# A change to a kernel

A Trainium2 kernel in raw Bass. Each change is traced through the code before it is run; then its result is given, and at the end why.

## The inputs

From the reference program:

~~~python
D_MODEL = 2048
BATCH = 1
SEQ = 1024
DEPTH = 1
DEC_BATCH = 8
DEC_SEQ = 4
PAST_LEN = 512
PAGE_SIZE = 128
D_MIX = D_MODEL
D_ATT = D_MIX // 2
D_SSM = D_MIX // 4
D_MEM = D_MIX - D_ATT - D_SSM
HEAD_DIM = 128
N_HEADS = D_ATT // HEAD_DIM
N_KV_HEADS = 2
GQA = N_HEADS // N_KV_HEADS
N_IDX_HEADS = 16
IDX_DIM = 64
MAX_TOPK = 256
Q_BLOCK = 128
SSM_GROUP = 16
N_SSM_GROUPS = D_SSM // SSM_GROUP
SSM_STATE = 64
N_MEM = 256
N_MEM_HEADS = 4
MEM_HEAD_DIM = D_MEM // N_MEM_HEADS
EPS = 1e-6
SPLITS = (D_ATT, N_KV_HEADS * HEAD_DIM, N_KV_HEADS * HEAD_DIM, D_ATT, N_IDX_HEADS * IDX_DIM, IDX_DIM, N_IDX_HEADS, D_SSM, D_SSM, D_MEM, D_MEM)
D_IN = D_ATT * 2 + N_KV_HEADS * HEAD_DIM * 2 + N_IDX_HEADS * IDX_DIM + IDX_DIM + N_IDX_HEADS + D_SSM * 2 + D_MEM * 2
kernel_name = 'hymba_dsa_s5_memory_decoder_step'
~~~

The reference program's inputs, by name, type and shape:

~~~text
x_prompt: float32 [1, 1024, 2048]
x_sample: float32 [8, 4, 2048]
mem_prompt: float32 [1, 256, 2048]
cache_k: float32 [1, 40, 128, 2, 128]
cache_v: float32 [1, 40, 128, 2, 128]
cache_kidx: float32 [1, 40, 128, 64]
cache_mem_k: float32 [1, 8, 256, 4, 128]
cache_mem_v: float32 [1, 8, 256, 4, 128]
state_ssm_re: float32 [1, 8, 32, 64]
state_ssm_im: float32 [1, 8, 32, 64]
page_table: int32 [8, 4]
g_norm: float32 [1, 2048]
w_in: float32 [1, 2048, 5712]
g_mem: float32 [1, 2048]
w_mem_kv: float32 [1, 2048, 1024]
lam_re: float32 [1, 32, 64]
lam_im: float32 [1, 32, 64]
log_dt: float32 [1, 32]
b_re: float32 [1, 32, 64, 16]
b_im: float32 [1, 32, 64, 16]
c_re: float32 [1, 32, 16, 64]
c_im: float32 [1, 32, 16, 64]
d_skip: float32 [1, 32, 16]
w_glu: float32 [1, 512, 1024]
w_out: float32 [1, 2048, 2048]
g_final: float32 [2048]
~~~

## The kernel

This version passes the check below. Parts that the changes do not touch are left out, as marked.

~~~python
import math
from contextlib import ExitStack
import numpy as np
import concourse.bass as bass
from concourse import mybir
F32 = mybir.dt.float32
F16 = mybir.dt.float16
BF16 = mybir.dt.bfloat16
I32 = mybir.dt.int32
ALU = mybir.AluOpType
ACT = mybir.ActivationFunctionType
AX_X = mybir.AxisListType.X
P = 128
D_MODEL, SEQ, DEC_BATCH, DEC_SEQ, PAST_LEN, PAGE = 2048, 1024, 8, 4, 512, 128
HEAD_DIM, N_HEADS, N_KV, GQA = 128, 8, 2, 4
N_IDX, IDX_DIM = 16, 64
GROUPS, GROUP, STATE = 32, 16, 64
# ... lines 18 to 22 left out
KT = D_MODEL // P
NS = DEC_BATCH * DEC_SEQ
TOK = SEQ + NS
QT = SEQ // P
PIECES = [(TOK // 3 * n, TOK // 3) for n in range(3)]
THIRDS = [(0, 384), (384, 384), (768, 256 + NS)]
LATE = (TOK - TOPK) // 2
LATE_PIECES = [(TOPK + LATE * n, LATE) for n in range(2)]
QI_CHUNKS = range(1, 9)
OFF_Q, OFF_K, OFF_V, OFF_GA = 0, 1024, 1280, 1536
OFF_QI, OFF_KI, OFF_U, OFF_GS, OFF_QM, OFF_GM = 2560, 3584, 3664, 4176, 4688, 5200
KIWI = IDX_DIM + N_IDX
SLAB = 256
CHUNK = 128
ROOT_H = 256.0
# ... lines 38 to 43 stand in the diff
KEPT = [OFF_Q + SLAB * s for s in range(6)] + [OFF_QM, OFF_QM + SLAB]
GATE = [OFF_GA + SLAB * s for s in range(4)] + [OFF_GS, OFF_GS + SLAB, OFF_GM, OFF_GM + SLAB]
LOOP_SLABS = [c for s in range(0, 8, 2) for c in (KEPT[s], GATE[s], KEPT[s + 1], GATE[s + 1])]
def stored(col):
    for n, c in enumerate(LOOP_SLABS):
        if c <= col < c + SLAB:
            return 2 * n + (col - c) // P
    raise ValueError(col)
_pieces = [OFF_QI + SLAB * s for s in range(4)] + [OFF_U + SLAB * s for s in range(2)] + LOOP_SLABS
# ... lines 53 to 59 stand in the diff
    src = io["w_in"][0].rearrange("(k p) n -> p k n", p=P)[:, :, col:col + w]
    eng.dma_start(wb[:, c % 2, :, 0:w], src).then_inc(w_loaded[c % 2], 16)
TILES = 16
KEYS_BEFORE = [0, 0, 64, 64, 64, 64, 64, 16]
VALUES_BEFORE = 16
PER = TILES // BATCHES
POW = SPAN + 1
INVALID, PAD, REPLACED, CUT, FAR = -2e38, -2.2e38, -3e38, -2.5e38, -1e30
IDX_TILES = list(range(TOPK // P, QT))
IDX_OFF = {t: P * sum(x + 1 for x in IDX_TILES if x < t) for t in IDX_TILES}
IDX_COLS = P * sum(x + 1 for x in IDX_TILES)
# ... lines 71 to 78 left out
    def __init__(self, eng, sem, base=0):
        self.eng, self.sem, self.base, self.n = eng, sem, base, 0
# ... lines 81 to 88 left out
def build_program(nc, io):
    top = ExitStack()
    def sb_in(ctx, name, shape, dt=F32):
        return ctx.enter_context(nc.sbuf_tensor(name, shape, dt))
    def sem(name):
        return top.enter_context(nc.semaphore(name))
    with top:
        dve_chain, pool_chain = Link(None, sem("dve_chain")), Link(None, sem("pool_chain"))
        ps = top.enter_context(nc.psum_tensor("ps", [P, 8, 512], F32))
        z_dram = nc.dram_tensor("z_scratch", (len(LOOP_SLABS) * 2, P, TOK), F32, kind="Internal").ap()
        u_dram = nc.dram_tensor("u_scratch", (D_SSM, TOK), F32, kind="Internal").ap()
        r_dram = nc.dram_tensor("inv_scratch", (N_KV * QT, P, GQA), F32, kind="Internal").ap()
        y_dram = nc.dram_tensor("y_scratch", (D_SSM, TOK), F32, kind="Internal").ap()
        k_dram = nc.dram_tensor("kern_scratch", (GROUPS, GROUP, SPAN * GROUP), F32, kind="Internal").ap()
        ident = sb_in(top, "ident", [P, P])
        wis = sb_in(top, "wis", [P, QT + 1, N_IDX])
        cmin = sb_in(top, "cmin", [P, P])
        score = sb_in(top, "score", [P, IDX_COLS])
        ones = sb_in(top, "ones", [P, P])
# ... lines 108 to 113 stand in the diff
            h_unit = sb_in(mid, "h_unit", [P, 1])
            par = sb_in(mid, "par", [P, 5, TILES])
            bbar = sb_in(mid, "bbar", [P, 2, TILES, GROUP])
            cT = sb_in(mid, "cT", [P, 2, TILES, GROUP])
            dsk = sb_in(mid, "dsk", [P, BATCHES, 2])
# ... lines 119 to 121 left out
            lam = sb_in(mid, "lam", [P, 3, TILES])
            bnat = sb_in(mid, "bnat", [P, 2, TILES, GROUP])
            pw = sb_in(mid, "pw", [P, 10])
            wb = sb_in(mid, "wb", [P, 2, KT, CHUNK])
            w16 = sb_in(mid, "w16", [P, 2, 2, KT, CHUNK], F16)
# ... lines 127 to 129 left out
            w_loaded = [sem(f"w_loaded{b}") for b in range(2)]
            w_summed, w_sized, unit_ready, w_high, w_split, act_link = (
# ... lines 132 to 137 stand in the diff
        late = ExitStack()
        with late:
            y_room = sb_in(late, "y_room", [P, (QT + 1) * D_MODEL])
            mixT = y_room[:, 0:KT * TOK].rearrange("p (k n) -> p k n", k=KT)
# ... lines 142 to 144 left out
            w_first = top.enter_context(nc.semaphore("w_first"))
            with ExitStack() as heads:
                kT = sb_in(heads, "kT", [P, N_KV, TOK])
                pages = sb_in(heads, "pages", [1, DEC_BATCH * (PAST_LEN // PAGE)], I32)
# ... lines 149 to 160 left out
                with ExitStack() as by_token:
                    kv_tok = sb_in(by_token, "kv_tok", [P, QT + 1, 2 * N_KV * HEAD_DIM])
# ... lines 163 to 168 stand in the diff
            block_f(nc, io, locals(), sem, sb_in)
def parameter_rooms(v):
    room = v["k_room"]
    return (room[0:TILES, 0:3 * P].rearrange("p (a n) -> p a n", a=3), room[:, 3 * P:5 * P].rearrange("p (a n) -> p a n", a=2),
            room[:, 5 * P:13 * P].rearrange("p (n j a s) -> p n j a s", n=2, j=BATCHES, a=2))
def block_a(nc, io, v, sem, sb_in):
    ident, cmin, h16, h_unit = (v[n] for n in ("ident", "cmin", "h16", "h_unit"))
    cT, dsk, ident16, h0, ps = (v[n] for n in ("cT", "dsk", "ident16", "h0", "ps"))
    lam, bnat, pw = (v[n] for n in ("lam", "bnat", "pw"))
    own = ExitStack()
    with own:
# ... lines 180 to 184 left out
        w16, wb, size, unit, qk_unit = (v[n] for n in ("w16", "wb", "size", "unit", "qk_unit"))
# ... lines 186 to 198 left out
        absolute = v["k_room"][:, 13 * P:15 * P].bitcast(BF16).rearrange("p (k n) -> p k n", k=4)
# ... lines 200 to 219 left out
        MT = N_MEM // P
# ... lines 221 to 247 left out
        def _(pool):
# ... lines 249 to 266 left out
            for n, name in enumerate(("b_re", "b_im")):
                pool.dma_start(bnat[:, n, :, :], io[name][0].rearrange("(i a) n c -> (a n) i c", a=2)).then_inc(params_loaded, 16)
# ... lines 269 to 282 left out
            nc.gpsimd.tensor_tensor(w16[:, 0, 1, :, 0:w], wb[:, 0, :, 0:w], w16[:, 0, 0, :, 0:w], ALU.subtract).then_inc(w_split, 1)
        def evac(eng, copy, parity, t):
# ... lines 285 to 291 left out
            at = (t - MT) * P
            for q in range(4):
                src = ps[:, q, :].rearrange("p (j n) -> p j n", j=4)[:, :, 0:n]
                high = h16[:, 0, 4 * q:4 * q + 4, at:at + n]
                if parity == 0:
                    eng.wait_ge(h_transposed, 4 * t + q + 1)
                    copy(high, src).then_inc(high_made, 1)
                else:
                    eng.wait_ge(high_made, 4 * (t - MT) + q + 1)
                    nc.vector.tensor_tensor(h16[:, 1, 4 * q:4 * q + 4, at:at + n], src, high, ALU.subtract).then_inc(evac_a[q % 2], 1)
        @block.scalar
        def _(act):
# ... lines 304 to 306 left out
            def sum_first():
                w = CHUNKS[0][1]
                act.wait_ge(v["w_loaded"][0], 16)
# ... lines 310 to 316 stand in the diff
                src = wb[:, 0, :, 0:CHUNKS[0][1]]
                nc.scalar.activation(src, src, ACT.Copy, scale=unit[:, 0, 1:2]).then_inc(act_link, 1)
                act.wait_ge(act_link, 1)
                nc.scalar.activation(w16[:, 0, 0, :, 0:CHUNKS[0][1]], src, ACT.Copy).then_inc(w_high, 1)
# ... lines 321 to 335 left out
        def _(dve):
# ... lines 337 to 344 left out
            nc.vector.tensor_reduce(g_max[0:1, 2:3], ps[0:1, 7, 0:P], AX_X, ALU.max).then_inc(g_reduced, 1)
# ... lines 346 to 348 left out
            for t in range(ALL + 1):
                if t < ALL:
                    b, n = t % 2, rows(t)
                    dve.wait_ge(squares, t + 1)
                    nc.vector.tensor_scalar(stat[0:n, 1, t:t + 1], stat[0:n, 0, t:t + 1], 1.0 / D_MODEL, EPS,
                                            ALU.mult, ALU.add).then_inc(mean_sq, 1)
# ... lines 355 to 369 left out
                    evac(dve, dve_copy, 1, t - 1)
                if t == ALL - 1:
# ... lines 372 to 378 stand in the diff
        @block.tensor
        def _(pe):
# ... lines 381 to 425 left out
            for n in range(2):
                for j in range(BATCHES):
                    nc.tensor.transpose(ps[:, 1 + n, j * P:(j + 1) * P], cnat[:, n, j, :, :].rearrange("p a n -> p (a n)"), ident[:])
def block_b(nc, io, v, sem, sb_in):
    ident, cmin, h16, h_unit, par, bbar = (v[n] for n in ("ident", "cmin", "h16", "h_unit", "par", "bbar"))
# ... lines 431 to 437 stand in the diff
        wb, w_loaded = v["wb"], v["w_loaded"]
        w16, size, unit, qk_unit = (v[n] for n in ("w16", "size", "unit", "qk_unit"))
        absolute = sb("absolute", [P, 4, CHUNK], BF16)
        HEAD_OF = {c: (col - OFF_Q) // P for c, (col, _) in enumerate(CHUNKS) if OFF_Q <= col < OFF_K}
        room = sb("room", [P, 8448])
        q16 = room[:, 0:8 * (SEQ - TOPK)].bitcast(F16).rearrange("p (c s n) -> p c s n", c=8, s=2)
        rel = room[:, 8 * (SEQ - TOPK):8 * (SEQ - TOPK) + 2 * SEQ].rearrange("p (a n) -> p a n", a=2)
        k16 = v["k_room"][:, 0:SEQ].bitcast(F16).rearrange("p (s n) -> p s n", s=2)
        at = 0
        def part(n):
            nonlocal at
# ... lines 449 to 484 left out
        MT = N_MEM // P
        kv_mem = score[:, D_MODEL:D_MODEL + 4 * D_MEM].rearrange("p (a n) -> p a n", a=2)
# ... lines 487 to 494 left out
        acc_done = sem("acc_done")
# ... lines 496 to 505 stand in the diff
        HEADS = len(IDX_TILES) * N_IDX
        N_CHUNKS = len(CHUNKS)
# ... lines 508 to 513 left out
        def width(c):
            return CHUNKS[c][1]
# ... lines 516 to 528 left out
        def _(sp):
            def load_u(t):
                sp.wait_ge(made, t + 1)
                if t:
                    sp.wait_ge(y_mm, t)
# ... lines 534 to 536 left out
                for j in range(SPAN):
                    at = slice(GROUP * j, GROUP * (j + 1))
                    sp.dma_start(u_in[at, :, DEC_BATCH:DEC_BATCH + BLKS], src[j]).then_inc(u_loaded, 16)
# ... lines 540 to 545 left out
            def spread_kernels(t):
                sp.wait_ge(kern_done, t + 1)
                for i in range(PER):
                    g = 2 * (PER * t + i)
                    sp.dma_start(k_dram[g:g + 2].rearrange("a c x -> c a x"), kern[32 * i:32 * i + GROUP, :, :]).then_inc(kern_stored, 16)
                sp.wait_ge(kern_stored, 16 * PER * (t + 1))
# ... lines 552 to 573 left out
        def _(pe):
# ... lines 575 to 615 left out
            def kernels(t):
                pe.wait_ge(made, t + 1)
                pe.wait_ge(gelu_done, t)
# ... lines 619 to 624 left out
                last.then_inc(kern_mm, 1)
# ... lines 626 to 628 left out
                last.then_inc(state_turned, 1)
            def drive(t):
                pe.wait_ge(kern_done, t + 1)
                pe.wait_ge(state_copied, t + 1)
# ... lines 633 to 639 left out
                last.then_inc(x_mm, 1)
            def answer(t):
                pe.wait_ge(states_ready, t + 1)
# ... lines 643 to 655 left out
                last.then_inc(y_mm, 1)
            for c in range(N_CHUNKS):
# ... lines 658 to 676 left out
                if x == 5 and t == BATCHES - 1:
                    pe.wait_ge(gelu_done, BATCHES)
# ... lines 679 to 685 left out
        def _(act):
            def sum_part(c, k):
                b, w = c % 2, width(c)
                if k == 0:
# ... lines 690 to 696 stand in the diff
                    for k in range(4):
                        sum_part(c, k)
            def split_high(c):
                b, w = c % 2, width(c)
                act.wait_ge(unit_ready, c + 1)
                src, high = wb[:, b, :, 0:w], w16[:, b, 0, :, 0:w]
                nc.scalar.activation(src, src, ACT.Copy, scale=unit[:, c % 4, 1:2]).then_inc(act_link, 1)
# ... lines 704 to 706 left out
                nc.scalar.activation(high, src, ACT.Copy).then_inc(w_high, 1)
# ... lines 708 to 722 left out
            def high_key(n):
# ... lines 724 to 731 left out
                nc.scalar.activation(kw_f[0:KIWI, t0:t0 + w], ps[0:KIWI, n, 0:w], ACT.Copy, scale=unit[0:KIWI, 0, 2:3]).then_inc(z_evac, 1)
# ... lines 733 to 755 left out
            def relu_pair(c, i):
                t = HOSTS[c]
                for a in range(2):
# ... lines 759 to 764 left out
                    nc.scalar.activation(rel[:, a, 0:(t + 1) * P], src, ACT.Relu, scale=qk_unit[:, 1 + i:2 + i]).then_inc(act_read, 1)
            every = slice(0, P)
            for a in range(MT):
                src = ps[:, 4 + 2 * a:6 + 2 * a, :].rearrange("p a n -> p (a n)")
                nc.scalar.activation(kv_mem[:, a, :], src, ACT.Copy).then_inc(kv_evac, 1)
# ... lines 770 to 791 left out
            for c in range(FIRST_U, N_CHUNKS):
                sub = (c - FIRST_U) % 2
                t, x = turn(c)
                if x == 1:
                    act.wait_ge(state_turned, t + 1)
                    nc.scalar.activation(w_state.rearrange("p i r n -> p r i n"), ps[:, 5:7, :].rearrange("p r (i n) -> p r i n", i=PER),
                                         ACT.Copy).then_inc(state_copied, 1)
# ... lines 799 to 802 left out
                if x == 5:
                    act.wait_ge(y_mm, t + 1)
                    if t:
                        act.wait_ge(y_stored, 16 * Y_DMAS * t)
                    nc.scalar.activation(y_out.rearrange("p a (x y) n -> p (a x) (y n)", y=2), ps[:, 3:7, 0:2 * MV],
                                         ACT.Gelu_apprx_tanh).then_inc(gelu_done, 1)
                    act.wait_ge(gelu_done, t + 1)
                    rows = y_dram[t * P:(t + 1) * P, :].rearrange("(i a c) n -> a c i n", a=2, c=GROUP)
                    for j in range(SPAN):
                        for a in range(2):
                            act.dma_start(rows[a][:, :, j * BLKS:(j + 1) * BLKS],
                                          y_out[GROUP * j:GROUP * (j + 1), a, :, DEC_BATCH:MV]).then_inc(y_stored, 16)
                    for q in range(DEC_SEQ):
                        for a in range(2):
                            n = SEQ + q * DEC_BATCH
                            act.dma_start(rows[a][:, :, n:n + DEC_BATCH],
                                          y_out[GROUP * q:GROUP * (q + 1), a, :, 0:DEC_BATCH]).then_inc(y_stored, 16)
# ... lines 820 to 837 left out
            act.wait_ge(y_stored, 16 * Y_DMAS * BATCHES)
# ... lines 839 to 841 left out
        def _(pool):
            for c in range(1, N_CHUNKS):
                b, w = c % 2, width(c)
                pool.wait_ge(w_high, c + 1)
                nc.gpsimd.tensor_tensor(w16[:, b, 1, :, 0:w], wb[:, b, :, 0:w], w16[:, b, 0, :, 0:w], ALU.subtract).then_inc(w_split, 1)
        @block.vector
        def _(dve):
            link = v["dve_chain"].on(dve)
            TSC, TT, STT = nc.vector.tensor_scalar, nc.vector.tensor_tensor, nc.vector.scalar_tensor_tensor
            copy, memset = nc.vector.tensor_copy, nc.vector.memset
            def set_unit(c):
# ... lines 853 to 860 stand in the diff
                if c < FIRST_U:
                    dve.wait_ge(unit_ready, c + 1)
# ... lines 863 to 873 left out
            def low_query(c, n):
# ... lines 875 to 878 left out
                STT(out=q16[:, c - 1, 1, mine], in0=ps[:, n, 0:w], scalar=Z_SHIFT, in1=q16[:, c - 1, 0, mine],
                    op0=ALU.mult, op1=ALU.subtract).then_inc(low_done, 1)
# ... lines 881 to 927 left out
            TSC(ang[:, 1, :, :], ang[:, 1, :, :], -1.0, np.pi / 2, ALU.mult, ALU.add).then_inc(ang_ready, 1)
# ... lines 929 to 1022 left out
            for c in HOSTS:
# ... lines 1024 to 1026 left out
                for h in range(N_IDX):
# ... lines 1028 to 1033 left out
                    else:
                        dve.wait_ge(acc_done, m)
                        STT(out=sc, in0=r, scalar=wi, in1=sc, op0=ALU.mult, op1=ALU.add).then_inc(acc_done, 1)
# ... lines 1037 to 1078 left out
            def finish_kernels(t):
                dve.wait_ge(kern_mm, t + 1)
# ... lines 1081 to 1084 left out
                last.then_inc(kern_done, 1)
            def run_states(t):
                dve.wait_ge(x_mm, t + 1)
# ... lines 1088 to 1117 left out
                TT(outi, s_[2], xs[:, 1], ALU.add).then_inc(states_ready, 1)
            done = 0
            for c in range(START, N_CHUNKS):
# ... lines 1121 to 1130 left out
                if x == 5 and t + 1 < BATCHES:
                    dve.wait_ge(y_mm, t + 1)
# ... lines 1133 to 1138 left out
                if x == 5 and t == BATCHES - 1:
                    dve.wait_ge(turned, 2)
                    for n in range(2):
# ... lines 1142 to 1147 stand in the diff
    with own:
        sb = lambda name, shape: sb_in(own, name, shape)
# ... lines 1150 to 1156 stand in the diff
        mem_kv = sb("mem_kv", [P, 2, 2, D_MEM])
        mkT_flat = v["y_room"][:, KT * TOK:KT * TOK + 4 * N_MEM]
# ... lines 1159 to 1169 left out
        kv_turned, kv_copied, kv_stored = sem("kv_turned"), sem("kv_copied"), v["kv_stored"]
# ... lines 1171 to 1174 left out
        SCALE = HEAD_DIM ** -0.5
# ... lines 1176 to 1183 left out
        def _(sp):
# ... lines 1185 to 1193 left out
            sp.dma_start(kT[:], pair(OFF_K)).then_inc(kv_loaded, 16)
            sp.dma_start(vT[:], pair(OFF_V)).then_inc(kv_loaded, 16)
            for n, name in enumerate(("out_mk", "out_mv")):
# ... lines 1197 to 1201 left out
                sp.dma_start(mixT[:, 12 + 2 * s:14 + 2 * s, :], pair(OFF_GM + SLAB * s)).then_inc(gate_m_loaded, 16)
            for s in range(4):
# ... lines 1204 to 1217 stand in the diff
            link = v["pool_chain"].on(pool)
            link(nc.gpsimd.iota(kmq[:], pattern=[[1, SEQ]], base=-(SEQ - P), channel_multiplier=-1,
# ... lines 1220 to 1228 stand in the diff
                c, n = GLU[i]
                t0, w = THIRDS[n]
# ... lines 1231 to 1268 left out
            for t in range(QT + 1):
# ... lines 1270 to 1274 left out
                last.then_inc(kv_turned, 1)
# ... lines 1276 to 1293 left out
        def _(act):
# ... lines 1295 to 1302 left out
            for t in range(QT + 1):
                n = P if t < QT else NS
# ... lines 1305 to 1310 stand in the diff
                if s >= 1:
                    u = s - 1
# ... lines 1313 to 1315 left out
                    nc.scalar.activation(pmT[:, 0, :, :].rearrange("p h n -> p (h n)"), ps[:, 4, :], ACT.Copy).then_inc(p_copied[0], 1)
                if s < QT:
                    act.wait_ge(nb_ready, s + 1)
                    if s >= 2:
                        act.wait_ge(p_turned, 2 * (s - 1))
                    for h in range(N_MEM_HEADS):
# ... lines 1322 to 1331 stand in the diff
                dve.wait_ge(glu_sig, i + 1)
                TT(ag[:, 0:w], ps[:, glu_bank(i), 0:w], sg[:, i % 2, 0:w], ALU.mult).then_inc(glu_used, 1)
# ... lines 1334 to 1338 left out
                if w_p < w:
                    o = mixT[:, 8 + c, SEQ:TOK].rearrange("p (b q) -> p q b", q=DEC_SEQ)
# ... lines 1341 to 1349 stand in the diff
                    dve.wait_ge(s_mm, s + 1)
                    src = ps[:, 0:2, :].rearrange("p a (h n) -> p (a h) n", h=2)
                    link(nc.vector.tensor_reduce(nmx[:, s, :], src, AX_X, ALU.max, negate=True))
                    TSC(nb[:, s, :], nmx[:, s, :], SCALE, None, ALU.mult).then_inc(nb_ready, 1)
# ... lines 1354 to 1359 left out
                if s < QT:
                    dve.wait_ge(exp_done, 4 * (s + 1))
                    link(nc.vector.reciprocal(rinv[:, s, :], rs[:, s, :]))
# ... lines 1363 to 1365 left out
                if s >= 1:
                    u = s - 1
# ... lines 1368 to 1373 stand in the diff
    for s in range(N_HEADS // 2):
        at = stored(OFF_Q + SLAB * s)
        src = z_dram[at:at + 2, :, t * P:(t + 1) * P].rearrange("c p n -> p c n")
        eng.dma_start(q_t[:, t % 2, 2 * s:2 * s + 2, :], src).then_inc(q_loaded[t % 2], 16)
def block_d(nc, io, v, sem, sb_in):
    ident, ps, z_dram, mixT, kT, kv_tok, score = (v[n] for n in ("ident", "ps", "z_dram", "mixT", "kT", "kv_tok", "score"))
# ... lines 1380 to 1386 stand in the diff
        pr = sb("pr", [P, 2, GQA, SEQ])
        prT = sb("prT", [P, 2, GQA, P])
        HEADS = QT * N_HEADS
# ... lines 1390 to 1392 left out
        spread_inv = sb("spread_inv", [P, 2, GQA * P])
# ... lines 1394 to 1414 left out
        def _(sp):
# ... lines 1416 to 1424 left out
            for u, (t, g) in enumerate(UNITS):
                if g == 0 and 1 <= t < QT - 1:
                    sp.wait_ge(s_mm, N_HEADS * t)
# ... lines 1428 to 1435 left out
                sp.dma_start(r_dram[u], rinv[:, GQA * u:GQA * (u + 1)]).then_inc(rinv_written, 16)
# ... lines 1437 to 1441 left out
        def _(pool):
            link = v["pool_chain"].on(pool)
            def prepare(t):
                n = (t + 1) * P
# ... lines 1446 to 1452 stand in the diff
            B, S = DEC_BATCH, DEC_SEQ
            late, qrow, spread, dist_e, row_mask, w_sum = (v[n] for n in ("late", "qrow", "spread", "dist_e", "row_mask", "w_sum"))
# ... lines 1455 to 1457 left out
            link(nc.gpsimd.memset(late[:], 3e38))
            link(A(out=late[:], in_=late[:], compare_op=ALU.is_ge, fill=INVALID, base=0, pattern=[[-1, NS]], channel_multiplier=1))
            by_b = late[:].rearrange("p (b q) -> p b q", q=S)
            link(A(out=by_b, in_=by_b, compare_op=ALU.is_ge, fill=INVALID, base=S - 1, pattern=[[S, B], [0, S]], channel_multiplier=-1))
# ... lines 1462 to 1477 left out
            for m in range(4):
                mine = slice(NS * m, NS * (m + 1))
                for p in range(B // 2):
                    at = S * (2 * p + m // 2)
                    last = nc.gpsimd.tensor_scalar(w_sum[mine, p, at:at + S], row_mask[mine, m, :], v["wi_col"][mine, p:p + 1], None, ALU.mult)
            link(last)
            for u, (t, g) in enumerate(UNITS):
# ... lines 1485 to 1489 left out
                nc.gpsimd.tensor_tensor(o, o, spread_inv[:, u % 2, :].rearrange("p (n j) -> p j n", j=GQA), ALU.mult).then_inc(mix_scaled, 1)
        @block.tensor
        def _(pe):
# ... lines 1493 to 1508 left out
            for s in range(STEPS):
                for j in range(GQA):
                    if s < len(UNITS):
# ... lines 1512 to 1524 stand in the diff
                    if j == 0 and 1 <= s <= len(UNITS):
                        pe.wait_ge(exp_done, GQA * s)
# ... lines 1527 to 1535 left out
                    copy(prT[:, parity, :, :].rearrange("p j n -> p (j n)"), ps[:, 4 + parity, :]).then_inc(p_copied[parity], 1)
        @block.scalar
# ... lines 1538 to 1543 stand in the diff
                        act.wait_ge(s_read, hh + 1)
                        if j == 0 and s >= 2:
                            act.wait_ge(p_turned, first_key_block[s - 1])
                        nc.scalar.activation(pr[:, s % 2, j, 0:n], lg[:, hh % 2, 0:n], ACT.Exp, bias=nmx[:, hh:hh + 1], scale=-1.0,
                                             accum_out=rs[:, hh:hh + 1]).then_inc(exp_done, 1)
                    copy_turned(act, nc.scalar.copy, turned_at(s, j), 0)
        @block.vector
        def _(dve):
# ... lines 1552 to 1557 left out
            def invert(u):
                dve.wait_ge(exp_done, GQA * (u + 1))
                nc.vector.reciprocal(rinv[:, GQA * u:GQA * (u + 1)], rs[:, GQA * u:GQA * (u + 1)]).then_inc(rinv_ready, 1)
            def gate(u):
                t, g = UNITS[u]
                dve.wait_ge(o_mm, first_key_block[u + 1])
                o = mixT[:, GQA * g:GQA * (g + 1), t * P:(t + 1) * P]
# ... lines 1565 to 1570 stand in the diff
                        hh = GQA * s + j
                        if g == 0 and j == 0 and t in IDX_TILES:
                            dve.wait_ge(dist_ready, t - IDX_TILES[0] + 1)
                        away = dist[:, t % 3, 0:n] if t in IDX_TILES else kmq[:, SEQ - n:SEQ]
                        dve.wait_ge(s_mm, hh + 1)
# ... lines 1576 to 1582 stand in the diff
                    copy_turned(dve, nc.vector.tensor_copy, turned_at(s, j), 1)
                    if j == 0 and s >= 2:
                        gate(s - 2)
def page_of(eng, io, v, b, n):
    at = b * (PAST_LEN // PAGE) + n
    return bass.ds(eng.value_load(v["pages"][0:1, at:at + 1], min_val=0, max_val=io["cache_k"].shape[1] - 1), 1)
def keys_room(room, at):
    return (room[:, at:at + 1024].rearrange("p (n d) -> p n d", n=PAST_LEN // PAGE),
            room[:, at + 1024:at + 2048].rearrange("p (n d) -> p n d", n=2))
# ... lines 1592 to 1603 left out
def block_e(nc, io, v, sem, sb_in):
    ident, ps, z_dram, mixT, kT, ki_s, score = (v[n] for n in ("ident", "ps", "z_dram", "mixT", "kT", "ki_s", "score"))
    late, qrow, spread, dist, w_sum, q_index = (v[n] for n in ("late", "qrow", "spread", "dist_e", "w_sum", "q_index"))
    B, S = DEC_BATCH, DEC_SEQ
# ... lines 1608 to 1614 left out
    with own:
# ... lines 1616 to 1650 left out
        top = sb("top_e", [P, 4, 2])
# ... lines 1652 to 1681 left out
        def _(sp):
            load_keys(sp, io, v, 2, key_room[2])
            for s in range(4):
                at = stored(OFF_Q + SLAB * s)
                sp.dma_start(q_s[:, 2 * s:2 * s + 2, :], z_dram[at:at + 2, :, SEQ:TOK].rearrange("c p n -> p c n")).then_inc(small_loaded, 16)
            for s in range(2):
                at = stored(OFF_QM + SLAB * s)
# ... lines 1689 to 1719 left out
        def _(pe):
# ... lines 1721 to 1813 left out
            for n in range(2):
                for half in range(2):
                    at = (2 * n + half) * P
# ... lines 1817 to 1856 left out
        def _(act):
# ... lines 1858 to 1924 left out
            for half in range(2):
                last = nc.scalar.activation(ov[:, half * 256:(half + 1) * 256], ps[:, LOGIT_BANK, half * 256:(half + 1) * 256], ACT.Copy,
                                            scale=inv[:, 1, half:half + 1])
            last.then_inc(o_copied, 1)
        @block.vector
        def _(dve):
            link = v["dve_chain"].on(dve)
            TSC, TT = nc.vector.tensor_scalar, nc.vector.tensor_tensor
            copy, reduce = nc.vector.tensor_copy, nc.vector.tensor_reduce
# ... lines 1934 to 1999 left out
            for h in range(4):
                for half in range(2):
                    at = SEQ + NS // 2 * half
# ... lines 2003 to 2006 left out
            for g in range(N_KV):
                for half in range(2):
                    x = N_KV * half + g
                    src = ps[:, LOGIT_BANK + 1, x * P:(x + 1) * P].rearrange("p (b g j q) -> p j b g q", b=STRIPS, g=N_KV, j=GQA)
                    for w in range(2):
                        at = SEQ + NS // 2 * half + NS // 4 * w
# ... lines 2013 to 2016 left out
def first_halves(v):
    score = v["score"]
# ... lines 2019 to 2022 left out
def block_f(nc, io, v, sem, sb_in):
    ps, mixT, score, ones, mix_size, unit = (v[n] for n in ("ps", "mixT", "score", "ones", "mix_size", "unit_f"))
    own = ExitStack()
    with own:
# ... lines 2027 to 2044 left out
        y_mm, banks_free, y_sq, ms_ready, rt_ready, fin = (sem(n) for n in ("yo_mm", "banks_free", "yo_sq", "ms_f", "rt_f", "fin_f"))
# ... lines 2046 to 2148 left out
        def _(dve):
            link = v["dve_chain"].on(dve)
            TSC, TT, STT = nc.vector.tensor_scalar, nc.vector.tensor_tensor, nc.vector.scalar_tensor_tensor
# ... lines 2152 to 2184 left out
            def add(link, s, b, t, i):
# ... lines 2186 to 2315 left out
~~~

## The check

Each version is built for the chip and then run in the instruction-level simulator with its race detector on. The run must end, and the outputs must be finite and agree with the reference within bounds. A version can fail by a data race, a semaphore race, a deadlock, NaN or inf, wrong values, a read of memory that it has not written, or a refusal by the build. The simulator fills memory that was never written with NaN and refuses most reads of bytes that still belong to an earlier tile.

## Change 1, to the kernel above

~~~diff
--- before.py
+++ after.py
@@ -38,6 +38,8 @@
 W_SHIFT = 2.0 ** -14
 M_SHIFT = 2.0 ** -15
 TINY = 1e-30
+ROOT_SHIFT = 2.0 ** -15
+LEAST = 1e-36
 SPAN = 8
 BLKS = SEQ // SPAN
 BATCHES = 4
@@ -53,7 +55,7 @@
 CHUNKS = [(OFF_KI, KIWI)] + [(c + d, CHUNK) for c in _pieces for d in (0, CHUNK)]
 FIRST_U, FIRST_Z = 9, 13
 START, PERIOD = 15, 7
-Z_SHIFT = 2.0 ** -12
+Z_SHIFT = 2.0 ** -13
 SLOPES = [2.0 ** (-8.0 * (h + 1) / N_HEADS) for h in range(N_HEADS)]
 def load_chunk(eng, io, wb, w_loaded, c):
     col, w = CHUNKS[c]
@@ -108,6 +110,8 @@
         qi_s = sb_in(top, "qi_s", [P, N_IDX // 2, NS])
         k_room = sb_in(top, "k_room", [P, D_MODEL])
         ki_s = sb_in(top, "ki_s", [P, 2, NS])
+        head_unit = sb_in(top, "head_unit", [P, N_HEADS + 2 * N_KV])
+        fit = sb_in(top, "fit", [P, 9 + N_HEADS])
         mid = ExitStack()
         with mid:
             h16 = sb_in(mid, "h16", [P, 2, KT, TOK], F16)
@@ -132,6 +136,8 @@
                 sem(n) for n in ("w_summed", "w_sized", "unit_ready", "w_high", "w_split", "act_link"))
             kv_evac, params_read = sem("kv_evac"), sem("params_read")
             kv_stored = sem("kv_stored")
+            batch_signals = x_mm, states_ready, kern_mm, kern_done, state_turned = (
+                *(sem(n) for n in ("x_mm", "states_ready", "kern_mm", "kern_done", "state_turned")),)
             rows_loaded = [sem(f"rows_loaded{n}") for n in range(DEC_BATCH)]
             block_a(nc, io, locals(), sem, sb_in)
             block_b(nc, io, locals(), sem, sb_in)
@@ -163,6 +169,7 @@
                     v_or_q = sb_in(by_token, "v_or_q", [P, N_KV * TOK])
                     kmq = sb_in(by_token, "kmq", [P, SEQ])
                     q_loaded = [sem(f"q_loaded{b}") for b in range(2)]
+                    q_high, q_low, fitted, k_split, k_moved = batch_signals
                     block_c(nc, io, locals(), sem, sb_in)
                     block_d(nc, io, locals(), sem, sb_in)
                 block_e(nc, io, locals(), sem, sb_in)
@@ -310,7 +317,7 @@
                 for k in range(4):
                     if k:
                         act.wait_ge(w_summed, k)
-                    nc.scalar.activation(absolute[:, :, 0:w], wb[:, 0, 4 * k:4 * k + 4, 0:w], ACT.Abs,
+                    nc.scalar.activation(absolute[:, :, 0:w], wb[:, 0, 4 * k:4 * k + 4, 0:w], ACT.Square, scale=ROOT_SHIFT,
                                          accum_out=size[:, 0, k:k + 1]).then_inc(w_summed, 1)
             def split_first():
                 act.wait_ge(unit_ready, 1)
@@ -372,7 +379,7 @@
                     dve.wait_ge(w_sized, 1)
                     u = [unit[:, 0, i:i + 1] for i in range(3)]
                     link(nc.vector.tensor_reduce(u[0], ps[:, 0, 0:4], AX_X, ALU.add))
-                    link(nc.vector.tensor_scalar(u[0], u[0], W_SHIFT, TINY, ALU.mult, ALU.max))
+                    link(nc.vector.tensor_scalar(u[0].bitcast(I32), u[0].bitcast(I32), 1, 0x1FBD1DF5, ALU.arith_shift_right, ALU.add))
                     nc.vector.reciprocal(u[1], u[0])
                     link(nc.vector.tensor_tensor(u[2], u[0], h_unit[:], ALU.mult))
                     nc.vector.tensor_scalar(qk_unit[:, 0:1], u[2], IDX_DIM ** -0.5 / Z_SHIFT ** 2, None, ALU.mult).then_inc(unit_ready, 1)
@@ -431,7 +438,7 @@
     cT, dsk, ident16, h0, ps = (v[n] for n in ("cT", "dsk", "ident16", "h0", "ps"))
     wis, score, qi_s, ki_s, h_last, ones = (v[n] for n in ("wis", "score", "qi_s", "ki_s", "h_last", "ones"))
     z_dram, u_dram, y_dram, k_dram = (v[n] for n in ("z_dram", "u_dram", "y_dram", "k_dram"))
-    lam, bnat, pw = (v[n] for n in ("lam", "bnat", "pw"))
+    lam, bnat, pw, head_unit = (v[n] for n in ("lam", "bnat", "pw", "head_unit"))
     own = ExitStack()
     with own:
         sb = lambda name, shape, dt=F32: sb_in(own, name, shape, dt)
@@ -496,10 +503,11 @@
         ang_ready = sem("ang_ready")
         sin_ready = sem("sin_ready")
         made = sem("made")
-        kern_mm, kern_done, kern_stored = sem("kern_mm"), sem("kern_done"), sem("kern_stored")
+        kern_mm, kern_done, kern_stored = v["kern_mm"], v["kern_done"], sem("kern_stored")
         near_loaded, u_loaded = sem("near_loaded"), sem("u_loaded")
-        state_turned, state_copied = sem("state_turned"), sem("state_copied")
-        x_mm, states_ready, y_mm, gelu_done, y_stored = (sem(n) for n in ("x_mm", "states_ready", "y_mm", "gelu_done", "y_stored"))
+        state_turned, state_copied = v["state_turned"], sem("state_copied")
+        x_mm, states_ready = v["x_mm"], v["states_ready"]
+        y_mm, gelu_done, y_stored = (sem(n) for n in ("y_mm", "gelu_done", "y_stored"))
         last_copied = sem("last_copied")
         out_stored = sem("out_stored_b")
         KW_READS = 4
@@ -690,7 +698,7 @@
                     act.wait_ge(w_loaded[b], 16 * (c // 2 + 1))
                 if c or k:
                     act.wait_ge(w_summed, 4 * c + k)
-                nc.scalar.activation(absolute[:, :, 0:w], wb[:, b, 4 * k:4 * k + 4, 0:w], ACT.Abs,
+                nc.scalar.activation(absolute[:, :, 0:w], wb[:, b, 4 * k:4 * k + 4, 0:w], ACT.Square, scale=ROOT_SHIFT,
                                      accum_out=size[:, b, k:k + 1]).then_inc(w_summed, 1)
             def sum_absolutes(c):
                 if c < N_CHUNKS:
@@ -853,8 +861,13 @@
                 dve.wait_ge(w_sized, c + 1)
                 u = [unit[:, c % 4, i:i + 1] for i in range(3)]
                 link(nc.vector.tensor_reduce(u[0], ps[:, 7, 0:4], AX_X, ALU.add))
-                link(TSC(u[0], u[0], W_SHIFT, TINY, ALU.mult, ALU.max))
+                link(TSC(u[0].bitcast(I32), u[0].bitcast(I32), 1, 0x1FBD1DF5, ALU.arith_shift_right, ALU.add))
                 nc.vector.reciprocal(u[1], u[0])
+                if c in HEAD_OF:
+                    TSC(head_unit[:, HEAD_OF[c]:HEAD_OF[c] + 1], u[0], h_unit[:], 1.0 / SLOPES[HEAD_OF[c]], ALU.mult, ALU.mult)
+                if OFF_K <= CHUNKS[c][0] < OFF_GA:
+                    x = N_HEADS + (CHUNKS[c][0] - OFF_K) // P
+                    TT(head_unit[:, x:x + 1], u[0], h_unit[:], ALU.mult)
                 if c in HEAD_OF:
                     link(TSC(unit[:, c % 4, 3:4], u[0], h_unit[:], 1.0 / SLOPES[HEAD_OF[c]], ALU.mult, ALU.mult))
                 TT(u[2], u[0], h_unit[:], ALU.mult).then_inc(unit_ready, 1)
@@ -1142,6 +1155,25 @@
                         copy(st_out[0:TILES, n, :], ps[0:TILES, 3, n * P:(n + 1) * P]).then_inc(last_copied, 1)
                     for n in range(2):
                         copy(st_out[:, 2 + n, :], ps[:, 5, n * P:(n + 1) * P]).then_inc(last_copied, 1)
+Q_FIT, K_FIT, AWAY_FIT, FAR_FIT, BACK_FIT, HEAD_FIT = 3, 4, 5, 6, 7, 9
+P_SHIFT = 2.0 ** 14
+def key_halves(kT):
+    both = kT[:].bitcast(F16)
+    return both[:, :, SEQ:2 * SEQ], both[:, :, 0:SEQ]
+def query_halves(v, b):
+    low = queries(v["v_or_q"])[:, b, :, :].rearrange("p h n -> p (h n)").bitcast(F16)[:, 0:N_HEADS * P]
+    at = KT * TOK + (2 - 2 * b) * N_HEADS * P // 2
+    high = v["y_room"][:, at:at + N_HEADS * P // 2].bitcast(F16)
+    return high.rearrange("p (h n) -> p h n", h=N_HEADS), low.rearrange("p (h n) -> p h n", h=N_HEADS)
+def high_queries(nc, act, v, t):
+    act.wait_ge(v["q_loaded"][t % 2], 64 * (t // 2 + 1))
+    nc.scalar.activation(query_halves(v, t % 2)[0], queries(v["v_or_q"])[:, t % 2], ACT.Copy,
+                         scale=v["fit"][:, Q_FIT:Q_FIT + 1]).then_inc(v["q_high"], 1)
+def low_queries(nc, dve, v, t):
+    dve.wait_ge(v["q_high"], BATCHES + t + 1)
+    high, low = query_halves(v, t % 2)
+    nc.vector.scalar_tensor_tensor(out=low, in0=queries(v["v_or_q"])[:, t % 2], scalar=v["fit"][:, Q_FIT:Q_FIT + 1], in1=high,
+                                   op0=ALU.mult, op1=ALU.subtract).then_inc(v["q_low"], 1)
 def block_c(nc, io, v, sem, sb_in):
     ident, ps, z_dram, y_dram, mixT, kT, kv_tok = (v[n] for n in ("ident", "ps", "z_dram", "y_dram", "mixT", "kT", "kv_tok"))
     own = ExitStack()
@@ -1150,7 +1182,10 @@
         w_glu = sb("w_glu_sb", [P, 4, 2 * D_SSM])
         yT = sb("yT", [P, 4, TOK])
         vT = v["v_or_q"][:].rearrange("p (g n) -> p g n", g=N_KV)
-        q_t, kmq, q_loaded = v["v_or_q"], v["kmq"], v["q_loaded"]
+        q_t, kmq, q_loaded, fit, head_unit = (v[n] for n in ("v_or_q", "kmq", "q_loaded", "fit", "head_unit"))
+        k_high, k_low = key_halves(kT)
+        k_room_high = q_t[:, SEQ:2 * SEQ].bitcast(F16).rearrange("p (g n) -> p g n", g=N_KV)
+        fitted, k_split, k_moved = (v[n] for n in ("fitted", "k_split", "k_moved"))
         qmT = sb("qmT", [P, 4, TOK])
         sg = sb("sg", [P, 2, 384])
         ag = sb("ag", [P, 384])
@@ -1204,14 +1239,15 @@
                 sp.dma_start(mixT[:, 2 * s:2 * s + 2, :], pair(OFF_GA + SLAB * s)).then_inc(gate_a_loaded, 16)
             sp.wait_ge(gate_a_loaded, 64)
             sp.wait_ge(kv_copied, QT + 1)
-            for t in range(2):
-                load_queries(sp, queries(q_t), z_dram, t, q_loaded)
+            load_queries(sp, queries(q_t), z_dram, 0, q_loaded)
             for n, name in enumerate(("out_k", "out_v")):
                 part = slice(n * 256, n * 256 + 256)
                 dst = io[name + "_p"][0, 0].rearrange("(t p) h d -> p t (h d)", p=P)
                 sp.dma_start(dst, kv_tok[:, 0:QT, part]).then_inc(kv_stored, 16)
                 dst = io[name + "_s"][0].rearrange("b s h d -> (b s) (h d)")
                 sp.dma_start(dst, kv_tok[0:NS, QT, part]).then_inc(kv_stored, 16)
+            sp.wait_ge(k_moved, BATCHES + 1)
+            load_queries(sp, queries(q_t), z_dram, 1, q_loaded)
             sp.wait_ge(kv_stored, 32 + 64)
         @block.gpsimd
         def _(pool):
@@ -1220,9 +1256,10 @@
                                 allow_small_or_imprecise_dtypes=True))
             link(nc.gpsimd.affine_select(out=kmq[:], in_=kmq[:], compare_op=ALU.is_ge, fill=FAR, base=SEQ - P,
                                          pattern=[[-1, SEQ]], channel_multiplier=1))
-            pool.wait_ge(kv_turned, QT + 1)
-            for g in range(N_KV):
-                link(nc.gpsimd.tensor_scalar(kT[:, g, 0:SEQ], kT[:, g, 0:SEQ], SCALE, None, ALU.mult))
+            pool.wait_ge(fitted, BATCHES + 1)
+            link(nc.gpsimd.tensor_scalar(kmq[:], kmq[:], fit[:, AWAY_FIT:AWAY_FIT + 1], -1e38, ALU.mult, ALU.max))
+            pool.wait_ge(k_split, BATCHES + 2)
+            nc.gpsimd.tensor_copy(k_high, k_room_high).then_inc(k_moved, 1)
         @block.tensor
         def _(pe):
             def glu(i):
@@ -1305,6 +1342,9 @@
                 act.wait_ge(kv_turned, t + 1)
                 nc.scalar.activation(kv_tok[0:n, t, :], ps[0:n, 4 + t % 2, :], ACT.Copy).then_inc(kv_copied, 1)
             gate(2)
+            act.wait_ge(fitted, BATCHES + 1)
+            act.wait_ge(kv_turned, QT + 1)
+            nc.scalar.activation(k_room_high, kT[:, :, 0:SEQ], ACT.Copy, scale=fit[:, K_FIT:K_FIT + 1]).then_inc(k_split, 1)
             act.wait_ge(mk_turned, 1)
             nc.scalar.activation(mkT_flat, ps[:, 6:8, :].rearrange("p a n -> p (a n)"), ACT.Copy).then_inc(mk_copied, 1)
             for s in range(QT + 1):
@@ -1322,10 +1362,23 @@
                         nc.scalar.activation(pm[:, s % 2, h, :], ps[:, h // 2, (h % 2) * N_MEM:(h % 2 + 1) * N_MEM],
                                              ACT.Exp, bias=nb[:, s, h:h + 1], scale=SCALE, accum_out=rs[:, s, h:h + 1]).then_inc(exp_done, 1)
                 gate(GLU_FIRST + s)
+            high_queries(nc, act, v, 0)
         @block.vector
         def _(dve):
             link = v["dve_chain"].on(dve)
             TSC, TT = nc.vector.tensor_scalar, nc.vector.tensor_tensor
+            def fit_halves():
+                reduce = nc.vector.tensor_reduce
+                reduce(fit[:, 0:1], head_unit[:, 0:N_HEADS], AX_X, ALU.max)
+                link(reduce(fit[:, 1:3], head_unit[:, N_HEADS:].rearrange("p (a g) -> p a g", a=2), AX_X, ALU.max))
+                link(TSC(fit[:, 0:3], fit[:, 0:3], 1.0 / Z_SHIFT, 1e-16, ALU.mult, ALU.max))
+                link(nc.vector.reciprocal(fit[:, Q_FIT:K_FIT + 1], fit[:, 0:2]))
+                link(TSC(fit[:, AWAY_FIT:AWAY_FIT + 1], fit[:, Q_FIT:Q_FIT + 1], fit[:, K_FIT:K_FIT + 1], 1.0 / SCALE, ALU.mult, ALU.mult))
+                TSC(fit[:, FAR_FIT:FAR_FIT + 1], fit[:, AWAY_FIT:AWAY_FIT + 1], FAR, -1e38, ALU.mult, ALU.max)
+                link(nc.vector.reciprocal(fit[:, BACK_FIT:BACK_FIT + 1], fit[:, AWAY_FIT:AWAY_FIT + 1]))
+                for h in range(N_HEADS):
+                    last = TSC(fit[:, HEAD_FIT + h:HEAD_FIT + h + 1], fit[:, BACK_FIT:BACK_FIT + 1], -SLOPES[h], None, ALU.mult)
+                last.then_inc(fitted, 1)
             def multiply(i):
                 c, n = GLU[i]
                 t0, w = THIRDS[n]
@@ -1341,9 +1394,13 @@
                     x = ag[:, w_p:w].rearrange("p (q b) -> p q b", q=DEC_SEQ)
                     last = TT(o, o, x, ALU.mult)
                 link(last)
+            fit_halves()
             dve.wait_ge(gate_s_loaded, 32)
             for i in range(GLU_FIRST):
                 multiply(i)
+            dve.wait_ge(k_split, BATCHES + 1)
+            nc.vector.scalar_tensor_tensor(out=k_low, in0=kT[:, :, 0:SEQ], scalar=fit[:, K_FIT:K_FIT + 1], in1=k_room_high,
+                                           op0=ALU.mult, op1=ALU.subtract).then_inc(k_split, 1)
             dve.wait_ge(gate_m_loaded, 32)
             for s in range(QT + 1):
                 if s < QT:
@@ -1368,6 +1425,7 @@
                     dve.wait_ge(o_mm, u + 1)
                     o = mixT[:, 12:16, u * P:(u + 1) * P]
                     TT(o, o, ps[:, 6 + u % 2, :].rearrange("p (h n) -> p h n", h=4), ALU.mult).then_inc(o_used, 1)
+            low_queries(nc, dve, v, 0)
 def queries(room):
     return room[:, 0:2 * N_HEADS * P].rearrange("p (b h n) -> p b h n", b=2, h=N_HEADS)
 def load_queries(eng, q_t, z_dram, t, q_loaded):
@@ -1380,7 +1438,9 @@
     own = ExitStack()
     with own:
         sb = lambda name, shape: sb_in(own, name, shape)
-        kmq, q_loaded = v["kmq"], v["q_loaded"]
+        kmq, q_loaded, fit = v["kmq"], v["q_loaded"], v["fit"]
+        k_high, k_low = key_halves(kT)
+        k_16 = (k_high, k_low)
         dist = sb("dist", [P, 3, SEQ])
         q_t = queries(v["v_or_q"])
         lg = sb("lg", [P, 2, SEQ])
@@ -1446,7 +1506,7 @@
                 if t >= IDX_TILES[0] + 3:
                     pool.wait_ge(s_read, N_HEADS * (t - 2))
                 d = dist[:, t % 3, 0:n]
-                link(nc.gpsimd.tensor_scalar(d, score[:, IDX_OFF[t]:IDX_OFF[t] + n], CUT, FAR, ALU.is_ge, ALU.mult))
+                link(nc.gpsimd.tensor_scalar(d, score[:, IDX_OFF[t]:IDX_OFF[t] + n], CUT, fit[:, FAR_FIT:FAR_FIT + 1], ALU.is_ge, ALU.mult))
                 nc.gpsimd.tensor_tensor(d, d, kmq[:, SEQ - n:SEQ], ALU.add).then_inc(dist_ready, 1)
             for t in IDX_TILES[:3]:
                 prepare(t)
@@ -1512,13 +1572,15 @@
                         t, g = UNITS[s]
                         hh = GQA * s + j
                         if g == 0 and j == 0:
-                            pe.wait_ge(q_loaded[t % 2], 64 * (t // 2 + 1))
+                            pe.wait_ge(v["q_low"], BATCHES + t + 1)
                         if hh >= 2:
                             pe.wait_ge(s_read, hh - 1)
+                        q_16 = query_halves(v, t % 2)
                         for x0 in range(0, (t + 1) * P, 512):
                             w = min(512, (t + 1) * P - x0)
-                            last = nc.tensor.matmul(ps[:, 2 * (hh % 2) + x0 // 512, 0:w], q_t[:, t % 2, GQA * g + j, :],
-                                                    kT[:, g, x0:x0 + w], start=True, stop=True)
+                            for i, (a, b) in enumerate(((0, 0), (0, 1), (1, 0))):
+                                last = nc.tensor.matmul(ps[:, 2 * (hh % 2) + x0 // 512, 0:w], q_16[a][:, GQA * g + j, :],
+                                                        k_16[b][:, g, x0:x0 + w], start=(i == 0), stop=(i == 2))
                         last.then_inc(s_mm, 1)
                     for u, k in valued_at(s, j):
                         value(u, k)
@@ -1538,6 +1600,8 @@
         def _(act):
             for s in range(len(UNITS) + 1):
                 for j in range(GQA):
+                    if j == 2 and s % 2 == 1 and (s + 1) // 2 < QT:
+                        high_queries(nc, act, v, (s + 1) // 2)
                     if s < len(UNITS):
                         n = (UNITS[s][0] + 1) * P
                         hh = GQA * s + j
@@ -1565,6 +1629,8 @@
                 nc.vector.tensor_tensor(o, o, ps[:, 6 + u % 2, :].rearrange("p (j n) -> p j n", j=GQA), ALU.mult).then_inc(o_used, 1)
             for s in range(STEPS):
                 for j in range(GQA):
+                    if j == 3 and s % 2 == 1 and (s + 1) // 2 < QT:
+                        low_queries(nc, dve, v, (s + 1) // 2)
                     if s < len(UNITS):
                         t, g = UNITS[s]
                         n = (t + 1) * P
@@ -1576,7 +1642,8 @@
                         src = ps[:, 2 * (hh % 2):2 * (hh % 2) + 2, :].rearrange("p a n -> p (a n)")[:, 0:n]
                         if hh >= 2:
                             dve.wait_ge(exp_done, hh - 1)
-                        nc.vector.tensor_tensor_reduce(out=lg[:, hh % 2, 0:n], in0=away, in1=src, scale=-SLOPES[GQA * g + j], scalar=3e38,
+                        nc.vector.tensor_tensor_reduce(out=lg[:, hh % 2, 0:n], in0=away, in1=src,
+                                                       scale=fit[:, HEAD_FIT + GQA * g + j:HEAD_FIT + GQA * g + j + 1], scalar=3e38,
                                                        op0=ALU.add, op1=ALU.min, accum_out=nmx[:, hh:hh + 1]).then_inc(s_read, 1)
                     if j == 1 and 1 <= s <= len(UNITS):
                         invert(s - 1)
~~~

### Trace

1. Hunks in order.
 - Constants: `ROOT_SHIFT` and `LEAST` are added (`LEAST` has no printed use); `Z_SHIFT` goes from 2^-12 to 2^-13.
 - Top: `head_unit` [P,12] and `fit` [P,17], both fp32.
 - `mid`: five semaphores are made early as `batch_signals`, later renamed `q_high, q_low, fitted, k_split, k_moved`.
 - block_a and block_b: `ACT.Abs` becomes `ACT.Square` with a scale, and the unit becomes a shift-and-add on int32 bits. `set_unit` also writes `head_unit`.
 - Helpers: `key_halves`, `query_halves`, `high_queries`, `low_queries`.
 - block_c: the key split over ACT, DVE and Pool, `fit_halves`, the scaling of `kmq`, and the query 1 load moved after `k_moved`.
 - block_d: three fp16 matmuls per piece, query splits inside the loops, and pointer scalars for `FAR_FIT` and the head scales.

2. Semaphore reuse. In block_b `kern_mm`, `kern_done`, `state_turned`, `x_mm` and `states_ready` each get one printed `last.then_inc` or equivalent per batch t=0..3, and their waits read `t + 1`, so each ends at 4. The tuple order maps x_mm→q_high, states_ready→q_low, kern_mm→fitted, kern_done→k_split, state_turned→k_moved. `fitted` goes to 5, and the waits ask `BATCHES + 1` = 5. `k_split` goes to 5 by ACT and 6 by DVE. DVE increments only after its own wait for 5, so the wait for 5 has one source. Pool waits for 6. `k_moved` goes to 5 and SP waits for 5. `q_high` and `q_low` reach 4+t+1, each from one engine in this phase. The counts agree.

3. Key bytes. `kT` as fp16 is [P,2,2112]. `k_low` is halves 0:1024, fp32 columns 0:512; `k_high` is halves 1024:2048, columns 512:1024. New-token columns 1024:1056 are untouched. DVE reads fp32 element i at byte 4i and writes byte 2i. Could the write overtake the read? At i=1 the write covers bytes 2-3 and the read of bytes 0-3 belonged to i=0, so an ascending stream is safe. Two tensor inputs with fp32 data stay at 1x: the Trainium skill's VectorE page gives two-source ops no two-port mode, so the half-split order that breaks overlap cannot arise.

4. `k_room_high` is `q_t[:, 1024:2048]` as fp16, [P,2,1024]. It lies over `vT`. ACT writes it after `kv_turned` reaches QT+1, so the PE transposes have read `vT`. It also lies over query buffer 1, columns 1024:2048; SP loads buffer 1 only after `k_moved`. Query 0 goes to 0:1024, disjoint. Pool overwrites kT columns 512:1024 after `k_split` is 6, when both ACT's and DVE's reads of those columns are complete. The removed Pool scaling by `SCALE` took its `kv_turned` wait with it; ACT now carries that wait, and Pool inherits it through `k_split`.

5. Could the block_c chain deadlock? ACT issues the key copy after `gate(2)`, waiting on `fitted`, which DVE gives before any `multiply`. DVE does `GLU_FIRST` multiplies, then waits for 5. There are 12 GLU items (4 chunks by 3 thirds, by `THIRDS`) and 9 loop steps of `gate(GLU_FIRST + s)`, so GLU_FIRST = 3 fits and gates 0 to 2 precede the copy. No cycle appears.

6. High queries. `KT * TOK` = 16896; y_room has 18432 columns. b=0: 17920:18432. b=1: 16896:17408. `mkT_flat` is 16896:17920, so the block_c write for t=0 misses it by construction, and b=1 is first written in block_d. Other tail users may sit in left-out lines.

7. block_d loops. Tile 1: ACT at s=1, j=2 waits `q_loaded[1]` ≥ 64 (four DMAs), writes high, `q_high` = 6. DVE at s=1, j=3 waits 6, writes low, `q_low` = 6. PE at s=2 waits 6. Tile 2: SP at unit t=1, g=0 waits `s_mm` ≥ 8, so all of tile 0's matmuls have read buffer 0, low and high alike. The next high write follows that load's semaphore. Tile 7: s=13, waits `64 * 4` on buffer 1 and 4+8=12. s=15 gives 8, skipped. ACT at s=1, j=2 needs nothing later than DVE j=1, and DVE at j=3 needs only ACT j=2, so neither closes a loop with PE's `s_read` wait.

8. Matmul group: three products per bank piece, start on i=0, stop on i=2, in sequence, with operands both fp16. high·high, high·low and low·high drop only low·low. No second group opens in that bank between.

9. Scale algebra. src' = q·k·fq·fk. away' = away·fq·fk/SCALE. The head scale is -slope·SCALE/(fq·fk). The product is -slope(away + SCALE·q·k), the old value. `FAR_FIT` = FAR·AWAY carries the same factor. Head columns: q uses 0..7, K 8..9, V 10..11, reduced as a=2. Column 8 of `fit` is never read; HEAD_FIT+7 = 16 is in range.

10. fp16 range. The elements' root sum times 2^-15 bounds w/u by 32768, about 34000 with the bit trick's few percent. The old product of bounds 2^14·2^-12 equals the new 2^15·2^-13, so z times `Z_SHIFT` keeps its ceiling up to those few percent. With a row norm of 256·√2048 = 11585, if that is what `ROOT_H` means, this is 46341, under 65504 even with 4% more. An all-zero chunk gives bits 0x1FBD1DF5, about 8e-20, whose reciprocal is finite, so losing `TINY` is harmless.

11. Is `arith_shift_right` then `ADD` on int32 right and legal? If ADD rounds through fp32, sums near 1e9 lose about 64 units, a relative change near 1e-5 in u. u and 1/u are used as a pair, so the result is unaffected. A raw-bit fp32 add of patterns would give about 8e-20 instead and ruin the fp16 cast. The Trainium skill's scalar-operand page describes such an add for uOp programs, but does not say which form this pair takes, nor that the pair is refused. This stays the largest uncertainty.

12. Pointer scalars. `tensor_tensor_reduce` now has `scale` as a [P,1] fp32 operand beside an immediate. VectorE reads such operands; whether this builder entry takes one there is not shown. `fit` is written in block_c before `fitted`. `head_unit` is written for all 12 chunks in `set_unit`, across a block boundary from its reader. On DVE each dependent step in `fit_halves` follows a `link`. The first unlinked reduce is followed by a linked one on a strict FIFO engine. Growth is 116 bytes per partition.

13. Weighing. No ordering, count or address fault was found. The riskiest new access is the reuse of `v_or_q` columns 1024:2048 for `k_room_high`, closed by `sp.wait_ge(k_moved, BATCHES + 1)`. What remains is operand legality at the int32 shift-and-add and the pointer `scale`; the forecast is a pass.

Verdict before the run: it passes the check (chance of passing: 71 in 100).

### Result

The version was refused by the build.

~~~text
AssertionError: tensor_scalar: op0=arith_shift_right and op1=add pair a bitwise op with an arithmetic op; both must be bitwise or both arithmetic (bypass pairs with either)
  line 2380, in kernel: build_program(nc, io)
  line 142, in build_program: block_a(nc, io, locals(), sem, sb_in)
  line 342, in block_a: @block.vector
  line 382, in _: link(nc.vector.tensor_scalar(u[0].bitcast(I32), u[0].bitcast(I32), 1, 0x1FBD1DF5, ALU.arith_shift_right, ALU.add))
~~~

## Trying a fix

The message, naming `block_a` line 382, says that one `tensor_scalar` pairs op0=arith_shift_right, a bitwise op, with op1=add, an arithmetic op. Step 11 of the trace named this int32 shift-and-add as its largest uncertainty. The same pair stands in `set_unit`. A repair can halve the bit pattern with an arithmetic op.

~~~diff
--- before.py
+++ after.py
@@ -380,5 +380,5 @@
                     u = [unit[:, 0, i:i + 1] for i in range(3)]
                     link(nc.vector.tensor_reduce(u[0], ps[:, 0, 0:4], AX_X, ALU.add))
-                    link(nc.vector.tensor_scalar(u[0].bitcast(I32), u[0].bitcast(I32), 1, 0x1FBD1DF5, ALU.arith_shift_right, ALU.add))
+                    link(nc.vector.tensor_scalar(u[0].bitcast(I32), u[0].bitcast(I32), 0.5, float(0x1FBD1DF5), ALU.mult, ALU.add))
                     nc.vector.reciprocal(u[1], u[0])
                     link(nc.vector.tensor_tensor(u[2], u[0], h_unit[:], ALU.mult))
@@ -862,5 +862,5 @@
                 u = [unit[:, c % 4, i:i + 1] for i in range(3)]
                 link(nc.vector.tensor_reduce(u[0], ps[:, 7, 0:4], AX_X, ALU.add))
-                link(TSC(u[0].bitcast(I32), u[0].bitcast(I32), 1, 0x1FBD1DF5, ALU.arith_shift_right, ALU.add))
+                link(TSC(u[0].bitcast(I32), u[0].bitcast(I32), 0.5, float(0x1FBD1DF5), ALU.mult, ALU.add))
                 nc.vector.reciprocal(u[1], u[0])
                 if c in HEAD_OF:
~~~

Both ops are now arithmetic. The sum of squares is not negative, so multiplying its int32 value by 0.5 equals the shift up to rounding; fp32 rounding near 1e9 moves the unit by about 1e-5, and u and 1/u stay a pair. No count or space changes. The risks are float immediates on int32 operands and faults that the refusal hid, chiefly the pointer `scale` of `tensor_tensor_reduce`. A pass is more likely than not. Chance of passing: 66 in 100.

The patched version passed the check.

The run confirms that the build takes two arithmetic ops on int32 operands with float immediates, and that values stay within bounds; the patched version was not run on a chip. The patch cures the fault for the check and keeps the change's bit-pattern root, giving up only the exact integer shift. The halved pattern may differ from it by fp32 rounding. Neither of the two edited places was tested alone. Halving with an arithmetic op was not the only repair open: by the message's rule the shift and the add could also stand in two chained instructions.

## Why change 1 failed

The deciding rule comes from the message: the two ops of one `tensor_scalar` must both be bitwise or both arithmetic, and bypass pairs with either. The replaced lines used `ALU.mult, ALU.max`, both arithmetic, which is why they built. The Trainium skill's page on scalar operands and raw-bit mode fits this, since raw bits pass in one mode and converted values in the other; that this is the builder's reason is likely only. That `set_unit` alone would be refused was not run.

On a chip. The build refuses this version, so no program exists and nothing reaches a chip.

The trace in hindsight. Step 11 reached the right line and asked "right and legal?", but spent itself on rounding of the integer add and left legality open because no rule was found. Step 13 then turned that open question into a forecast of a pass. The assumption was that a bitwise op and an arithmetic op may share one instruction. The printed line showed a shift followed by `ALU.add`, where the line it replaced had two arithmetic ops; the page on raw-bit mode, which step 11 touched, has logical shifts work on unconverted bits. That contrast was enough to make refusal the leading risk.

The other open item in step 13, the pointer `scale` of `tensor_tensor_reduce`, was no fault for the check: the patched version keeps it unchanged.

To carry over. When a change puts two ops into one `tensor_scalar`, classify each as bitwise (shifts included) or arithmetic; a mixed pair such as `arith_shift_right` with `add` is refused by this build and needs either two chained instructions or a pair of one kind; bypass pairs with either.
